# A change to a kernel

A Trainium2 kernel in raw Bass. Each change is traced through the code before it is run; then its result is given, and at the end why.

## The inputs

From the reference program:

~~~python
D_MODEL = 1024
BATCH = 1
SEQ = 512
DEPTH = 2
GRID_W = 64
CTX_LEN = 256
D_MIX = D_MODEL
HEAD_DIM = 64
POOL_GROUPS = 4
POOL_WINDOWS = (2, 4, 8, 16)
POOL_DIM = D_MIX // 4
POOL_GROUP_DIM = POOL_DIM // POOL_GROUPS
NA_HEADS = (D_MIX - POOL_DIM) // 2 // HEAD_DIM
NA_DIM = NA_HEADS * HEAD_DIM
NA_KH = 8
NA_KW = 16
RET_HEADS = (D_MIX - POOL_DIM - NA_DIM) // HEAD_DIM
RET_DIM = RET_HEADS * HEAD_DIM
RET_CHUNK = 128
D_FF = 2816
CONV_W = 3
ROPE_BASE = 10000.0
ROT_QUARTER = HEAD_DIM // 4
EPS = 1e-6
NEG_INF = -1e30
IN_SIZES = (POOL_DIM, NA_DIM, NA_DIM, NA_DIM, RET_DIM, RET_DIM, RET_DIM, RET_DIM)
IN_DIM = sum(IN_SIZES)
SPLIT_POINTS = tuple(int(s) for s in np.cumsum(IN_SIZES)[:-1])
DEPTH_2 = 1
MEM_TOKENS = 256
MLA_HEADS = 8
MLA_NOPE = 64
MLA_ROPE = 32
MLA_V = 64
MLA_Q_RANK = 256
MLA_KV_RANK = 128
Q_BLOCK = 128
HY_WIDTH = D_MODEL - MLA_HEADS * MLA_V
HY_ORDER = 2
HY_DIRS = 2
HY_BANDS = 16
HY_EMB = 1 + 2 * HY_BANDS
HY_FFN = 64
HY_TARGET = 1e-2
OFF_Q = 0
def setup_inputs(seed=0):
    out = dict(first_inputs(seed))
    for name, value in second_inputs(seed + 1).items():
        if name != "x":
            out[name + "_2"] = value
    return out
def setup_inputs(seed=0):
    import zlib
    import numpy as np
    out = dict(_drawn_inputs(seed))
    spreads = {}
    factors = {'norm1_g': 3.088,
     'na_rpb': 8.0,
     'ret_gn_g': 7.065,
     'norm2_g': 2.959,
     'conv_b': 2.903,
     'q_norm_g_2': 3.444,
     'hy_freq_2': 5.769,
     'attn_out_g_2': 3.779,
     'hy_out_g_2': 3.539,
     'cross_norm_g_2': 8.0,
     'mem_norm_g_2': 8.0,
     'ffn_norm_g_2': 2.827,
     'b_route_group_2': 23.953,
     'b_route_expert_2': 14.23,
     'final_norm_g_2': 7.795}
    for name, (base, spread) in spreads.items():
        noise = np.random.default_rng([zlib.crc32(name.encode()), seed]).standard_normal(out[name].shape)
        drawn = base * np.exp(spread * noise) if base else spread * noise
        out[name] = __import__('jax').numpy.asarray(drawn.astype(out[name].dtype))
    for name, factor in factors.items():
        out[name] = (out[name] * factor).astype(out[name].dtype)
    return out
~~~

## The kernel

This version passes the check below. Parts that the changes do not touch are left out, as marked.

~~~python
import contextlib
import math
import numpy as np
import concourse.bass as bass
from concourse import mybir
from concourse.alu_op_type import AluOpType as ALU
F32 = mybir.dt.float32
F32R = mybir.dt.float32r
ACT = mybir.ActivationFunctionType
AX = mybir.AxisListType.X
P = 128
D = 1024
KT = D // P
S = 512
CTX = 256
T = S + CTX
DEPTH = 2
GRID_W = 64
NEG_INF = -1e30
EPS = 1e-6
HEAD = 64
HEADS = 6
WINDOWS = (2, 4, 8, 16)
D_FF = 2816
FT = D_FF // P
# ... lines 26 to 36 left out
POOL, NAQ, NAK, RQ, RK, GATE, NPX = 0, 2, 5, 8, 11, 14, 17
MQ, MKV, MKR, HY = 0, 2, 3, 4
def strip_plan():
# ... lines 40 to 44 left out
    modulation = [(("w_mod", l), r(D), r(c, c + 256)) for l in range(DEPTH) for c in range(0, 6 * D, 256)]
# ... lines 46 to 80 left out
        self.at, self.n = {}, 0
    def add(self, name, count):
        self.at[name] = self.n
# ... lines 84 to 97 left out
def pack_vectors(x):
# ... lines 99 to 120 left out
    bias = np.concatenate([x["b_route_group_2"][0], x["b_route_expert_2"][0]])
    put("route_b", np.broadcast_to(np.tile(bias, 4), (P, 144)))
    return out
def constants():
# ... lines 125 to 142 left out
    for q in range(P):
        first = q % 32 < 16
# ... lines 145 to 155 left out
    for q in range(64, 96):
        first = q < 80
# ... lines 158 to 177 left out
    w = np.full((P, 2), 2.0 / NFFT)
    w[0, 0] = 1.0 / NFFT
    rank = np.broadcast_to(np.arange(8, 0, -1)[None, :], (P, 8))
    earlier = p < np.arange(P)[None, :]
    slot = np.broadcast_to(SLOTS * np.arange(EXPERTS)[None, :], (P, EXPERTS))
    groups = (p % 32 == np.arange(2)[None, :]).astype(f)
# ... lines 184 to 201 stand in the diff
    stream = np.zeros((STRIPS, P, STRIP), np.float32)
    for i, ((name, l), rows, cols) in enumerate(PLAN):
        stream[i, :, :WIDTH[i]] = pack_strip(x[name][l], rows, cols)
    out["stream"] = stream
    experts = np.empty((EXPERTS, P, 3 * STRIP), np.float32)
    both = np.concatenate([x[name][0].reshape(EXPERTS, KT, P, 256) for name in ("w_gate_2", "w_up_2")], axis=3)
    experts[:, :, :2 * STRIP] = both.transpose(0, 2, 1, 3).reshape(EXPERTS, P, 2 * STRIP)
# ... lines 209 to 221 left out
class Signal:
    def __init__(self, nc, name):
        self.sem = nc.alloc_semaphore(name)
        self.base = self.n = 0
    def up(self, by=1):
        self.n += by
        return self.sem
    def at(self, k):
        return self.base + k
    def now(self):
        return self.base + self.n
# ... lines 233 to 235 left out
def settle(engine, instruction, signal):
    instruction.then_inc(signal.up(), 1)
    engine.wait_ge(signal.sem, signal.now())
class Unit:
    def __init__(self, need, weight, tiles, partitions, width, rows=None):
        self.need, self.weight, self.tiles, self.rows = need, weight, tiles, rows
        self.partitions, self.width = partitions, width
def tiles_in(width, *areas):
    return [a[:, i * width:(i + 1) * width] for a in areas for i in range(a.shape[1] // width)]
def pieces(width):
    return [(a, min(a + 512, width)) for a in range(0, width, 512)]
# ... lines 247 to 249 left out
class ModulationProducts:
    def __init__(self, b, first, count, bank, partial):
        self.b, self.first, self.count, self.partial = b, first, count, partial
        self.partial_ps, self.sums_ps = bank[:, 0:256], bank[:, 256:512]
        self.copied, self.summed = b.sig("partial_copied"), b.sig("partial_summed")
        self.ends = []
    def products(self, pe, n):
# ... lines 257 to 260 left out
        for half in range(2):
# ... lines 262 to 268 left out
    def copy(self, act, n):
        act.wait_ge(self.b.done.sem, self.ends[n])
        if n >= 2:
            act.wait_ge(self.summed.sem, self.summed.at(n - 1))
        act.activation(self.partial[n % 2], self.partial_ps, ACT.Copy).then_inc(self.copied.up(), 1)
    def sum(self, pe, n):
        pe.wait_ge(self.copied.sem, self.copied.at(n + 1))
        for t in range(2):
            c = 2 * (2 * n + t)
            mm = pe.matmul(self.sums_ps[:, c:c + 2], self.partial[n % 2][:, t * P:(t + 1) * P], self.b.sum_groups, start=True, stop=True)
        mm.then_inc(self.summed.up(), 1)
    def finish(self, dve):
        b, vstep = self.b, self.b.sig("vector_step")
        dve.wait_ge(self.summed.sem, self.summed.at(self.count))
        ps = self.sums_ps[:, 0:4 * self.count].rearrange("p (m s) -> p m s", s=2)
# ... lines 284 to 294 left out
class Builder:
    def __init__(self, nc, t, out):
# ... lines 297 to 299 left out
        def alloc(name, cols, twin=False):
            at = (nc.sbuf_base + 31) // 32 * 32
            area = nc.alloc_sbuf_tensor(name, [P, cols], F32)[:, :]
# ... lines 303 to 307 left out
        self.xn = alloc("xn", KT * T, twin=True)
# ... lines 309 to 315 left out
        self.small = alloc("small", 128)
        self.work = alloc("work", 10888, twin=True)
        self.ps = nc.alloc_psum_tensor("ps", [P, 4096], F32)[:, :]
        self.ident = self.base[:, 0:P]
        self.ones = self.base[:, P:2 * P]
        self.group = self.base[:, 2 * P:3 * P]
        self.freq_w = self.base[:, 3 * P:3 * P + 2]
        self.rank = self.base[:, 3 * P + 2:3 * P + 10]
        self.earlier = self.base[:, 3 * P + 10:4 * P + 10]
        self.first_slot = self.base[:, 4 * P + 10:4 * P + 42]
        self.token_number = self.base[:, 4 * P + 42:4 * P + 46]
        self.sum_groups = self.base[:, 4 * P + 46:4 * P + 48]
# ... lines 328 to 333 stand in the diff
        self.done = self.sig("product_done")
    def sig(self, name):
        if name not in self.signals:
            self.signals[name] = Signal(self.nc, name)
        return self.signals[name]
    @contextlib.contextmanager
    def stage(self):
        with self.nc.Block(no_gpsimd_drain=True) as block:
            yield block
        for s in self.signals.values():
            s.close()
# ... lines 345 to 347 left out
    def bank(self, b, width=512, rows=P, first=0):
        return self.ps[first:first + rows, b * 512:b * 512 + width]
    def load_strips(self, sp):
# ... lines 351 to 379 left out
        self.ahead = 2
# ... lines 381 to 385 left out
    def load(self, items):
        landed = self.sig("inputs_landed")
        with self.stage() as block:
            @block.scalar
            def _(act):
                for dst, src in items:
                    act.dma_start(dst, src).then_inc(landed.up(16), 16)
                act.wait_ge(landed.sem, landed.now())
    def norm(self, dst, src, kt, width, segments, tmp, load=(), ahead=None):
# ... lines 395 to 397 left out
        scaled, shifted, vstep = self.sig("scaled"), self.sig("shifted"), self.sig("vector_step")
# ... lines 399 to 404 left out
        with self.stage() as block:
            @block.scalar
            def _(act):
# ... lines 408 to 410 left out
                for k in range(kt):
# ... lines 412 to 414 left out
                    if k == min(3, kt - 1):
                        for n, value, low, high in views:
                            self.strip(act, n)
                            act.activation(high, value, ACT.Copy).then_inc(strip_high.up(), 1)
                act.wait_ge(summed.sem, summed.at(kt // pair))
                act.activation(rstd, mean, ACT.Sqrt, scale=1.0 / (kt * P), bias=EPS).then_inc(rooted.up(), 1)
                done = 0
                for k in range(kt):
                    for a, b, gain, shift in segments:
                        done += 1
                        if shift is not None:
                            act.wait_ge(scaled.sem, scaled.at(done))
                            act.activation(dst(k)[:, a:b], dst(k)[:, a:b], ACT.Identity, bias=shift(k)).then_inc(shifted.up(), 1)
                if load:
                    act.wait_ge(landed.sem, landed.now())
            @block.tensor
            def _(pe):
                for j in range(kt // pair):
                    before = paired if pair == 2 else squared
                    pe.wait_ge(before.sem, before.at(j + 1))
                    for a, b in pieces(width):
                        mm = pe.matmul(mean[:, a:b], self.ones, sq[2 * j % 4][:, a:b], start=j == 0, stop=j == kt // pair - 1)
                    mm.then_inc(summed.up(), 1)
# ... lines 438 to 453 left out
    def project(self, units, strips, finish, sources, banks_each=1):
        first = len(self.freed_at)
# ... lines 456 to 459 left out
        ahead, self.ahead = self.ahead, 0
# ... lines 461 to 511 left out
            def _(sp):
                self.load_strips(sp)
# ... lines 514 to 535 left out
    def attention(self, heads, nq, width, depth, q, k, bias, v, outs, scale, tmp, modulation=None):
        nk = width // P
        scored, tk = self.sig("scored"), self.sig("max_taken")
        exped, normed, turned = self.sig("exponentials"), self.sig("normalised"), self.sig("turned")
        copied, valued, stored = self.sig("turned_copied"), self.sig("valued"), self.sig("stored")
        vstep, bias_in = self.sig("vector_step"), self.sig("bias_landed")
        n_out = len(outs(0))
        pbuf = [tmp[:, i * width:(i + 1) * width] for i in range(3)]
        at = 3 * width
        pt = [tmp[:, at + i * nk * nq * P:at + (i + 1) * nk * nq * P].rearrange("p (k q) -> p k q", k=nk) for i in range(2)]
        at += 2 * nk * nq * P
        gt = [tmp[:, at + i * 960:at + (i + 1) * 960] for i in range(2)]
        stat = self.small[:, 0:16].rearrange("p (a b) -> p a b", a=4)
        units = heads * nq
# ... lines 550 to 553 left out
        share = [range(u * modulation.count // units, (u + 1) * modulation.count // units) if modulation else () for u in range(units)]
        with self.stage() as block:
# ... lines 556 to 600 left out
                def _(pool):
                    for h in range(heads):
                        if h >= 2:
                            pool.wait_ge(tk.sem, tk.at((h - 1) * nq))
                        pool.dma_start(gt[h % 2], bias(h)).then_inc(bias_in.up(16), 16)
                        pool.wait_ge(bias_in.sem, bias_in.now())
            @block.sync
            def _(sp):
                self.load_strips(sp)
            @block.vector
            def _(dve):
                def top(u):
# ... lines 613 to 633 left out
                def store(h):
                    for n in range(n_out):
                        m = h * n_out + n
                        dve.wait_ge(valued.sem, valued.at(m + 1))
                        dst = outs(h)[n]
                        r0, rows = dst.base_partition(), dst.shape[0]
                        dve.tensor_copy(dst, opsum[m % len(opsum)][r0:r0 + rows, 0:nq * P]).then_inc(stored.up(), 1)
# ... lines 641 to 652 left out
            def _(act):
                def exponentials(u):
                    b = u % 4
                    act.wait_ge(tk.sem, tk.at(u + 1))
                    if not bias and u >= 3:
                        act.wait_ge(turned.sem, turned.at(u - 2))
                    src, s = (pbuf[u % 3], 1.0) if bias else (spsum[u % score_buffers], scale)
                    act.activation(pbuf[u % 3], src, ACT.Exp, bias=stat[:, 1, b:b + 1], scale=s,
                                   accum_out=stat[:, 2, b:b + 1]).then_inc(exped.up(), 1)
# ... lines 662 to 671 left out
    def _turn_copy(self, act, u, nq, nk, turned, copied, valued, n_out, pt, tpsum):
        h, i = divmod(u, nq)
        if i == 0 and h >= 2:
            act.wait_ge(valued.sem, valued.at((h - 1) * n_out))
        act.wait_ge(turned.sem, turned.at(u + 1))
        act.activation(pt[h % 2][:, :, i * P:(i + 1) * P], tpsum.rearrange("p (k q) -> p k q", k=nk), ACT.Copy).then_inc(copied.up(), 1)
    def start(self):
        landed, done = self.sig("inputs_landed"), self.sig("conditioned")
        zeroed = self.sig("zeroed")
        with self.stage() as block:
            @block.sync
            def _(sp):
                self.load_strips(sp)
            @block.scalar
            def _(act):
                for dst, src in ((self.vec, self.t["vectors"]), (self.base, self.t["base"])):
                    act.dma_start(dst, src).then_inc(landed.up(16), 16)
                act.dma_start(self.h, self.t["tokens"]).then_inc(self.sig("tokens_landed").up(16), 16)
                act.wait_ge(landed.sem, landed.now())
                act.wait_ge(zeroed.sem, zeroed.at(1))
                act.activation(self.cond[:, :, 0:2], self.v("c", 0, 16).rearrange("p (k s) -> p k s", s=2), ACT.Silu).then_inc(done.up(), 1)
                act.wait_ge(done.sem, done.now())
            @block.vector
            def _(dve):
                dve.memset(self.cond, 0.0).then_inc(zeroed.up(), 1)
    def modulation(self):
        work = ModulationProducts(self, 0, MOD_FIRST, self.bank(0), tiles_in(256, self.work[:, 0:512]))
        with self.stage() as block:
            @block.tensor
            def _(pe):
                for n in range(MOD_FIRST):
                    work.products(pe, n)
                work.sum(pe, MOD_FIRST - 1)
            @block.sync
            def _(sp):
                self.load_strips(sp)
            @block.scalar
            def _(act):
                for n in range(MOD_FIRST):
                    work.copy(act, n)
                act.wait_ge(self.sig("tokens_landed").sem, 16)
            @block.vector
            def _(dve):
                work.finish(dve)
    def segments(self, l, which, need_ctx=True):
# ... lines 717 to 721 left out
    def input_projection(self, l, need_ctx):
        xn = self.xn.rearrange("p (k t) -> p k t", k=KT)
        px = self.big[:, 0:NPX * T].rearrange("p (n t) -> p n t", n=NPX)
        pv = self.big[:, NPX * T:NPX * T + 6 * 768].rearrange("p (n c) -> p n c", n=6)
        self.px, self.pv = px, pv
        units, dst = [], []
        for m in range(NPX):
            width = T if need_ctx or NAK <= m < RQ or RK <= m < GATE else S
            units.append(Unit([m // 2], halves(m), range(KT), P, width))
            dst.append(px[:, m, 0:width])
        for c in range(3):
            for n in range(6):
                units.append(Unit([9 + c], lambda w, j: w[0].rearrange("p (k c) -> p k c", k=KT)[:, j, :], range(KT), P, 256,
                                  slice(n * P, (n + 1) * P)))
                dst.append(pv[:, n, c * 256:(c + 1) * 256])
# ... lines 737 to 742 stand in the diff
        px, y = self.px, self.xn.rearrange("p (k t) -> p k t", k=KT)
        w = self.work
# ... lines 745 to 750 stand in the diff
        landed = self.sig("inputs_landed")
        step, ready = [self.sig("pool_step"), self.sig("vector_step")], [self.sig("pooled_0"), self.sig("pooled_1")]
        done = self.sig("product_done")
        def windows(eng, n):
            settle(eng, eng.memset(buf[n][0], 0.0), step[n])
            for a, b, o in runs:
                settle(eng, eng.tensor_copy(buf[n][0][:, o:o + b - a], px[:, n, a:b]), step[n])
            lo, hi = 1, width
            settle(eng, eng.tensor_tensor(buf[n][1][:, 1:width], buf[n][0][:, 0:width - 1], buf[n][0][:, 1:width], ALU.add), step[n])
            for level in range(2 + 2 * n):
                dst = buf[n][(level + 1) % 4]
                if level > 0:
                    src, half = buf[n][level % 4], 2 ** (level - 1)
# ... lines 764 to 767 left out
                if group >= 0:
                    r = slice(64 * group, 64 * group + 64)
                    for a, b, o in runs:
                        settle(eng, eng.tensor_tensor(buf[n][4][r, a:b], dst[r, o:o + b - a], inv[r, n, a:b], ALU.mult), step[n])
            for a, b, o in runs:
                eng.tensor_tensor(buf[n][4][:, a:b], buf[n][4][:, a:b], px[:, n, a:b], ALU.subtract).then_inc(ready[n].up(), 1)
        with self.stage() as block:
            @block.sync
            def _(sp):
# ... lines 777 to 782 stand in the diff
                windows(pool, 0)
            @block.vector
            def _(dve):
                dve.wait_ge(landed.sem, landed.at(16))
                windows(dve, 1)
                for n in range(2):
                    dve.wait_ge(done.sem, done.at(n + 1))
                    for a, b, o in runs:
                        dve.tensor_scalar(y[:, n, a:b], self.ps[:, n * 1024 + a:n * 1024 + b], self.v(("pool_scale", l), n), None, ALU.mult)
# ... lines 792 to 801 left out
    def rotate(self):
        px = self.px
        tmp = [self.work[:, i * S:(i + 1) * S] for i in range(2)]
        tiles = [RQ, RQ + 1, RQ + 2, RK, RK + 1, RK + 2]
        self._rotate([px[:, m, 0:S] for m in tiles], P, self.rope_table, tmp)
    def _rotate(self, tiles, rows, table, tmp):
        r = slice(0, rows)
        cos, sin, swap = table[:, 0:S], table[:, S:2 * S], table[:, 2 * S:2 * S + P]
        done, turned, cosined = self.sig("product_done"), self.sig("sines_taken"), self.sig("cosines_taken")
        with self.stage() as block:
            @block.tensor
            def _(pe):
                for i, t in enumerate(tiles):
                    if i >= 8:
                        pe.wait_ge(turned.sem, turned.at(i - 7))
                    pe.matmul(self.ps[r, i % 8 * 512:i % 8 * 512 + S], swap[r, r], t, start=True, stop=True).then_inc(done.up(), 1)
            @block.gpsimd
            def _(pool):
                for i, t in enumerate(tiles):
                    pool.wait_ge(done.sem, done.at(i + 1))
                    pool.tensor_tensor(t, t, cos[r, :], ALU.mult).then_inc(cosined.up(), 1)
            @block.vector
            def _(dve):
                for i, t in enumerate(tiles):
                    dve.wait_ge(done.sem, done.at(i + 1))
                    settle(dve, dve.tensor_tensor(tmp[i % 2][r, :], self.ps[r, i % 8 * 512:i % 8 * 512 + S], sin[r, :], ALU.mult), turned)
                    dve.wait_ge(cosined.sem, cosined.at(i + 1))
# ... lines 829 to 847 stand in the diff
            return slice(64 * (h % 2), 64 * (h % 2) + 64)
        self.attention(
            HEADS, 2, CTX, 1,
            q=lambda h, i: [px[rows(h), NAQ + h // 2, S + i * P:S + (i + 1) * P]],
            k=lambda h: [[(0, CTX, px[rows(h), NAK + h // 2, S:T])]],
            bias=None,
            v=lambda h, j, n: pv[:, 4 + j, h * 64:(h + 1) * 64],
            outs=lambda h: [y[rows(h), 2 + h // 2, S:T]],
            scale=HEAD ** -0.5, tmp=self.work)
    def retention(self, l, need_ctx):
        px, pv, y = self.px, self.pv, self.xn.rearrange("p (k t) -> p k t", k=KT)
        w = self.work
        at = [0]
# ... lines 861 to 869 left out
        at[0] = 644
        mask, qtab = take(HEADS, P), take(2, 3, P)
        kd, cd = take(2, HEADS), take(2, 3)
        at[0] = 2208
# ... lines 874 to 881 left out
        landed, vstep, argued = self.sig("inputs_landed"), self.sig("vector_step"), self.sig("argued")
        powered, masked, scored = self.sig("powered"), self.sig("masked"), self.sig("scored")
        turned, decayed, updated = self.sig("turned"), self.sig("keys_decayed"), self.sig("state_updates")
        carried, queried = self.sig("states_carried"), self.sig("queries_decayed")
        weighed, valued, stored = self.sig("weighed"), self.sig("valued"), self.sig("stored")
        half = [slice(0, 64), slice(64, 128)]
# ... lines 888 to 890 left out
        tps = [self.bank(6, 384), self.bank(7, 384)]
        sps = [self.bank(6), self.bank(7)]
        cps = [self.bank(4, 256), self.bank(5, 256)]
        yps = [self.bank(0), self.bank(1)]
        ycps = [self.bank(2, 256), self.bank(3, 256)]
        chunks = [(c, c * P) for c in range(4)] + ([(4, S), (5, S + P)] if need_ctx else [])
        with self.stage() as block:
            @block.sync
            def _(sp):
                sp.dma_start(table, self.t["ramp"]).then_inc(landed.up(16), 16)
            @block.tensor
            def _(pe):
                def turn(n):
# ... lines 904 to 909 left out
                    mm.then_inc(turned.up(), 1)
# ... lines 911 to 922 left out
                def scores(p):
# ... lines 924 to 933 left out
                    mm.then_inc(scored.up(), 1)
                def values(p):
# ... lines 936 to 938 left out
                    if p >= 2:
                        pe.wait_ge(stored.sem, stored.at(p - 1))
# ... lines 941 to 981 left out
            def _(pool):
                pool.wait_ge(powered.sem, powered.at(5))
                pool.tensor_tensor(mask, mask, diag.unsqueeze(1).to_broadcast([P, HEADS, P]), ALU.add).then_inc(masked.up(), 1)
                for p in range(3):
# ... lines 986 to 989 left out
                    for d in range(2):
                        ins = pool.tensor_tensor(qd[p % 2][d][:, 0:qw].rearrange("p (c i) -> p c i", c=n),
# ... lines 992 to 995 left out
            def _(dve):
                dve.wait_ge(landed.sem, landed.at(16))
                for h in range(HEADS):
                    ins = dve.tensor_scalar(arg[:, h, :], fwd, self.v(("decay_f", l), h), None, ALU.mult)
# ... lines 1000 to 1029 left out
                def store(p):
                    dve.wait_ge(valued.sem, valued.at(p + 1))
                    ins = dve.tensor_copy(y[:, 5 + p, 0:S], yps[p % 2])
                    if need_ctx:
                        ins = dve.tensor_copy(y[:, 5 + p, S:T], ycps[p % 2])
                    ins.then_inc(stored.up(), 1)
# ... lines 1036 to 1054 left out
        px, y = self.px, self.xn.rearrange("p (k t) -> p k t", k=KT)
        width = T if need_ctx else S
# ... lines 1057 to 1061 left out
        varied, rooted, vstep, gated = self.sig("varied"), self.sig("rooted"), self.sig("vector_step"), self.sig("gated")
# ... lines 1063 to 1099 left out
        width = segments[-1][1]
        units = [Unit([m // 2], halves(m), range(KT), P, width) for m in range(KT)]
# ... lines 1102 to 1109 left out
        self.project(units, 4, finish, banks_each=2, sources=[(src(k)[:, 0:width], self.work[:, k * width:(k + 1) * width]) for k in range(KT)])
# ... lines 1111 to 1115 left out
        xn = self.xn.rearrange("p (k t) -> p k t", k=KT)
        width = T if need_ctx else S
        g = self.big[:, 0:FT * width].rearrange("p (m t) -> p m t", m=FT)
        self.g = g
        self.ahead = 0
# ... lines 1121 to 1126 left out
        done, copied, convolved = self.sig("product_done"), self.sig("copied"), self.sig("convolved")
        silued, zeroed, vstep, gated = self.sig("silued"), self.sig("zeroed"), self.sig("vector_step"), self.sig("gated")
# ... lines 1129 to 1135 left out
        first = len(self.freed_at)
# ... lines 1137 to 1143 left out
            def _(pool):
                pool.memset(w[:, 0:4 * 772], 0.0).then_inc(zeroed.up(), 1)
# ... lines 1146 to 1164 left out
            def _(sp):
                self.load_strips(sp)
# ... lines 1167 to 1223 left out
        width = T if need_ctx else S
        g, segments = self.g, self.gates(l, 5, need_ctx)
        units = [Unit([2 * m, 2 * m + 1], lambda w, j: w[j // 11].rearrange("p (k c) -> p k c", k=FT // 2)[:, j % 11, :], range(FT), P, width)
                 for m in range(KT)]
        def finish(eng, i, ps):
            for a, b, gate in segments:
                ins = eng.scalar_tensor_tensor(out=self.h[:, i, a:b], in0=ps[:, a:b], scalar=gate(i), in1=self.h[:, i, a:b],
                                               op0=ALU.mult, op1=ALU.add)
            return ins
# ... lines 1233 to 1236 left out
        xn = self.xn.rearrange("p (k t) -> p k t", k=KT)
# ... lines 1238 to 1247 left out
        width = T if need_ctx else S
# ... lines 1249 to 1253 left out
    def xns(self, n, width, col=0):
# ... lines 1255 to 1261 left out
        settle(eng, eng.scalar_tensor_tensor(out=arg, in0=k, scalar=-two_pi_hi, in1=arg, op0=ALU.mult, op1=ALU.add), vstep)
        settle(eng, eng.scalar_tensor_tensor(out=arg, in0=k, scalar=-two_pi_lo, in1=arg, op0=ALU.mult, op1=ALU.add), vstep)
        top = float(np.nextafter(np.float32(math.pi), np.float32(0)))
        return eng.tensor_scalar(arg, arg, top, -top, ALU.min, ALU.max)
    def hyena_inputs(self):
        xn = self.xn
# ... lines 1268 to 1282 left out
        done, vstep, ready, sined = self.sig("product_done"), self.sig("vector_step"), self.sig("reduced"), self.sig("sined")
        with self.stage() as block:
            @block.tensor
            def _(pe):
                pe.matmul(self.ps[0:64, 0:S], self.v("w1", 0, 64)[0:33, :], feats[0:33, 0:S], start=True, stop=True).then_inc(done.up(), 1)
                pe.wait_ge(sined.sem, sined.at(2))
                pe.matmul(self.ps[0:64, 512:512 + S], self.v("w2", 0, 64)[0:64, :], h[0][0:64, :], start=True, stop=True).then_inc(done.up(), 1)
            @block.vector
            def _(dve):
                dve.memset(h[1][64:65, :], 1.0)
                for i in range(2):
                    r = slice(0, 64)
                    dve.wait_ge(done.sem, done.at(i + 1))
                    settle(dve, dve.tensor_scalar(h[i][r, :], self.ps[r, i * 512:i * 512 + S], f(i)[r, :], f(2 + i)[r, :], ALU.add, ALU.mult), vstep)
                    self.sine(dve, h[i][r, :], k[r, :], vstep).then_inc(ready.up(), 1)
            @block.scalar
            def _(act):
                act.activation(decay, decay, ACT.Abs).then_inc(sined.up(), 1)
                for i in range(2):
                    act.wait_ge(ready.sem, ready.at(i + 1))
                    act.activation(h[i][0:64, :], h[i][0:64, :], ACT.Sin).then_inc(sined.up(), 1)
        exped, multiplied = self.sig("exponentials"), self.sig("multiplied")
        units = [(t, c) for t in range(4) for c in range(4)]
        with self.stage() as block:
            @block.tensor
            def _(pe):
                for u, (t, c) in enumerate(units):
                    if u >= 8:
                        pe.wait_ge(multiplied.sem, multiplied.at(u - 7))
                    pe.matmul(self.bank(u % 8), h[1][0:65, t * P:(t + 1) * P], filt[0:65, c * S:(c + 1) * S], start=True, stop=True).then_inc(done.up(), 1)
            @block.scalar
            def _(act):
                for u, (t, c) in enumerate(units):
                    if u >= 2:
                        act.wait_ge(multiplied.sem, multiplied.at(u - 1))
                    act.activation(ex[u % 2], decay[:, c * S:(c + 1) * S], ACT.Exp, scale=minus_time[:, t:t + 1]).then_inc(exped.up(), 1)
            @block.vector
            def _(dve):
                for u, (t, c) in enumerate(units):
                    dve.wait_ge(done.sem, done.at(u + 1))
                    dve.wait_ge(exped.sem, exped.at(u + 1))
                    dve.tensor_tensor(taps[:, t, c * S:(c + 1) * S], self.bank(u % 8), ex[u % 2], ALU.mult).then_inc(multiplied.up(), 1)
# ... lines 1325 to 1366 left out
        xn = self.xns(KT, S)
        p2 = self.bigs(0, 16, S)
        self.p2 = p2
        units = []
# ... lines 1371 to 1374 left out
        def finish(eng, i, ps):
            n = 96 if i == MKR else P
            return eng.tensor_copy(p2[0:n, i, :], ps)
        self.project(units, 8, finish, sources=[(xn[:, k, :], self.work[:, 6144 + k * S:6144 + (k + 1) * S]) for k in range(KT)])
# ... lines 1379 to 1382 left out
        done, vstep, conv, turned = self.sig("product_done"), self.sig("vector_step"), self.sig("convolved"), self.sig("turned")
        copied, centre = self.sig("copied"), self.sig("centred")
# ... lines 1385 to 1418 left out
        tmp = [self.work[:, 6144 + i * S:6144 + (i + 1) * S] for i in range(4)]
# ... lines 1420 to 1460 left out
        squared, rooted, normed = self.sig("squared"), self.sig("rooted"), self.sig("normalised")
# ... lines 1462 to 1464 left out
            def _(act):
                for t in range(4):
                    act.activation(tmp[t], z[t], ACT.Square, accum_out=ss[:, t:t + 1]).then_inc(squared.up(), 1)
                act.wait_ge(squared.sem, squared.at(4))
                act.activation(rs, ss, ACT.Sqrt, scale=1.0 / S, bias=EPS).then_inc(rooted.up(), 1)
# ... lines 1470 to 1479 left out
            def _(pe):
                pe.wait_ge(normed.sem, normed.at(4))
                for i in range(4):
                    for t in range(4):
                        mm = pe.transpose(self.bank(i)[:, t * P:(t + 1) * P], z[t][:, i * P:(i + 1) * P], self.ident)
                    mm.then_inc(turned.up(), 1)
# ... lines 1486 to 1495 left out
        units, dst = [], []
# ... lines 1497 to 1505 left out
        def finish(eng, i, ps):
            if eng is self.nc.scalar:
                return eng.activation(dst[i], ps, ACT.Copy)
            return eng.tensor_copy(dst[i], ps)
        self.project(units, 2, finish, sources=[(p2[:, m, :], self.work[:, i * S:(i + 1) * S]) for i, m in enumerate((MQ, MQ + 1, MKV))])
        tmp = [self.work[:, i * S:(i + 1) * S] for i in range(2)]
# ... lines 1512 to 1514 left out
            def _(dve):
                for h in range(MLA_HEADS):
                    dve.tensor_copy(kk[64:96, h, :], p2[64:96, MKR, :])
        def rows(h):
            return slice(64 * (h % 2), 64 * (h % 2) + 64)
# ... lines 1520 to 1529 left out
        xn = self.xns(KT, S)
# ... lines 1531 to 1535 left out
        units, dst = [], []
# ... lines 1537 to 1560 left out
        xn = self.xns(KT, S)
        w = self.work[:, 9600:9888].rearrange("p (k c) -> p k c", k=KT)
        tokens = self.work[:, 0:4 * D].rearrange("p (t c) -> p t c", t=4)
        tmp = self.work[:, 4 * D:9088]
        at = [0]
# ... lines 1566 to 1571 left out
        one_g, ex, picked = take(4, 4), take(4, 4), take(4, 32)
        e_in, one_1, one_2, rest, weight = take(4, 8), take(4, 8), take(4, 8), take(4, 8), take(4, 8)
        comb, chosen_1, chosen_2, chosen, position = take(4, 32), take(4, 32), take(4, 32), take(4, 32), take(4, 32)
        top, total, v1, v2, p1, p2, m = (take(4) for _ in range(7))
        pos, crowd = take(4), take(4)
        self.share = self.small[:, 64:72]
# ... lines 1578 to 1585 left out
        done, vstep, exped, ready = self.sig("product_done"), self.sig("vector_step"), self.sig("exponentials"), self.sig("argued")
# ... lines 1587 to 1715 left out
            def _(sp):
                self.sparse.load_first(sp)
                sp.wait_ge(token_copied.sem, token_copied.at(4))
                sp.dma_start(self.tokens_dram.rearrange("(t p) c -> p t c", p=P), tokens).then_inc(stored.up(16), 16)
                sp.wait_ge(copied.sem, copied.at(1))
                sp.dma_start(self.comb_dram, comb_t[0:32, :]).then_inc(stored.up(16), 16)
                sp.wait_ge(stored.sem, stored.at(32))
# ... lines 1723 to 1728 left out
            def _(sp):
                with sp.If(flag(sp) == 0):
                    sparse.sync(sp)
                with sp.Else():
                    dense.sync(sp)
            @block.tensor
            def _(pe):
                with pe.If(flag(pe) == 0):
                    sparse.tensor(pe)
                with pe.Else():
                    dense.tensor(pe)
            @block.scalar
            def _(act):
                with act.If(flag(act) == 0):
                    sparse.scalar(act)
                with act.Else():
                    dense.scalar(act)
            @block.vector
            def _(dve):
                with dve.If(flag(dve) == 0):
                    sparse.vector(dve)
                with dve.Else():
                    dense.vector(dve)
            @block.gpsimd
            def _(pool):
                with pool.If(flag(pool) == 0):
                    sparse.gpsimd(pool)
                with pool.Else():
                    dense.gpsimd(pool)
# ... lines 1758 to 1767 left out
            def _(pe):
                for t in range(4):
                    for k in range(KT):
                        mm = pe.transpose(ps[t][:, k * P:(k + 1) * P], self.x[:, k, t * P:(t + 1) * P], self.ident)
                    mm.then_inc(turned.up(), 1)
# ... lines 1773 to 1796 left out
            def _(sp):
                sp.dma_start(gain, self.t["last_gain"]).then_inc(landed.up(16), 16)
                for t in range(4):
                    sp.wait_ge(ready.sem, ready.at(t + 1))
                    sp.dma_start(self.out[t * P:(t + 1) * P, :], y[:, t, :]).then_inc(stored.up(16), 16)
                sp.wait_ge(stored.sem, stored.at(64))
# ... lines 1803 to 1817 left out
class DenseExperts:
    turns = EXPERTS // 2
    def __init__(self, b):
# ... lines 1821 to 1828 left out
        self.gu_landed = [nc.alloc_semaphore(f"dense_gate_up_landed_{i}") for i in range(2)]
        self.dn_landed = [nc.alloc_semaphore(f"dense_down_landed_{i}") for i in range(2)]
        self.comb_landed = [nc.alloc_semaphore(f"combine_landed_{i}") for i in range(2)]
        self.cleared = nc.alloc_semaphore("dense_shares_cleared")
        (self.up_done, self.silued, self.hidden_done, self.down_done, self.added, self.weighed) = (
            nc.alloc_semaphore("dense_" + n) for n in ("up_done", "silu_done", "hidden_done", "down_done", "added", "silu_weighed"))
# ... lines 1835 to 1912 left out
class SparseExperts:
    turns = EXPERTS // 4
    def __init__(self, b):
# ... lines 1916 to 1928 left out
        self.gu_landed = [nc.alloc_semaphore(f"gate_up_landed_{i}") for i in range(4)]
        self.dn_landed = [nc.alloc_semaphore(f"down_landed_{i}") for i in range(4)]
# ... lines 1931 to 2050 left out
~~~

## The check

Each version is built for the chip and then run in the instruction-level simulator with its race detector on. The run must end, and the outputs must be finite and agree with the reference within bounds. A version can fail by a data race, a semaphore race, a deadlock, NaN or inf, wrong values, a read of memory that it has not written, or a refusal by the build. The simulator fills memory that was never written with NaN and refuses most reads of bytes that still belong to an earlier tile. The race detector takes semaphore waits and drains, with what follows from them, as order. Queue order serves between TensorE's matmuls and transposes, except in the row-tile case below; on another engine it does not order a compute instruction's write after an earlier compute instruction's read, whatever the distance. It also counts as data races, when nothing orders them, two engines on one PSUM bank and 32-partition quadrant, reads included; two matmuls from different row tiles of one tiling mode into one bank and quadrant; and two Pool instructions in which different Q7 cores both read or both write the same 16 partitions, the cores being counted from each operand's start partition. A wait on an engine's compute instruction covers its earlier compute instructions. Most reads of SBUF or PSUM bytes last written under another tensor's name are refused, padding included.

## Change 1, to the kernel above

~~~diff
--- before.py
+++ after.py
@@ -184,18 +184,22 @@
     out["base"] = np.concatenate([np.eye(P), np.ones((P, P)), group, w, rank, earlier, slot, p + P * np.arange(4)[None, :], groups], axis=1)
     return {k: np.ascontiguousarray(v.astype(np.float32)) for k, v in out.items()}
 BASE_COLS = 4 * P + 48
+WINDOW = (0, 1, 3, 4)
+def by_columns(area):
+    return area.rearrange("p (h r c) -> p r h c", h=8, r=8)
 def pack_bias(rpb):
-    qc = np.arange(GRID_W)
-    start = np.clip(qc - 8, 0, GRID_W - 16)
-    kc = np.arange(GRID_W)
-    valid = (kc[None, :] >= start[:, None]) & (kc[None, :] < start[:, None] + 16)
-    dc = np.clip(kc[None, :] - qc[:, None] + 15, 0, 30)
-    out = np.full((DEPTH, HEADS, 2, GRID_W, 15, GRID_W), NEG_INF, np.float32)
-    for a in range(2):
-        for s in range(1, 15):
-            picked = rpb[:, :, s - a][:, :, dc]
-            out[:, :, a, :, s, :] = np.where(valid, picked, np.float32(NEG_INF))
-    return out.reshape(DEPTH * HEADS, P, 15 * GRID_W)
+    out = np.empty((DEPTH, 3, 4, 2, P, 256), np.float32)
+    for i in range(4):
+        q, k = np.arange(P), np.arange(256)
+        qc, qr = 8 * (2 * i + q // 64) + q % 8, q % 64 // 8
+        kc, kr = 8 * (WINDOW[i] + k // 64) + k % 8, k % 64 // 8
+        start = np.clip(qc - 8, 0, GRID_W - 16)
+        valid = (kc[None, :] >= start[:, None]) & (kc[None, :] < start[:, None] + 16)
+        dc = np.clip(kc[None, :] - qc[:, None] + 15, 0, 30)
+        dr = kr[None, :] - qr[:, None] + 7
+        picked = np.where(valid, rpb[:, :, dr, dc], np.float32(NEG_INF))
+        out[:, :, i] = picked.reshape(DEPTH, 3, 2, P, 256)
+    return out.transpose(0, 1, 2, 4, 3, 5).reshape(DEPTH * 12, P, 512)
 def lay_out(x):
     x = {k: np.asarray(v) for k, v in x.items()}
     out = dict(constants())
@@ -328,6 +332,7 @@
         self.cond = self.work[:, 10632:10888].rearrange("p (k s) -> p k s", k=KT)
         self.x = self.h[:, :, 0:S]
         self.issued = 0
+        self.value_rows = [nc.dram_tensor(f"value_rows_{l}", [S, 384], F32, kind="Internal").ap() for l in range(DEPTH)]
         self.ahead = 0
         self.freed_at = []
         self.landed = [nc.alloc_semaphore(f"strip_landed_{i}") for i in range(RING)]
@@ -737,6 +742,11 @@
         def finish(eng, i, ps):
             if eng is self.nc.scalar:
                 return eng.activation(dst[i], ps, ACT.Copy)
+            if NAQ <= i < RQ:
+                ins = eng.tensor_copy(by_columns(dst[i][:, 0:S]), ps[:, 0:S].rearrange("p (r h c) -> p r h c", r=8, h=8))
+                if units[i].width > S:
+                    ins = eng.tensor_copy(dst[i][:, S:T], ps[:, S:T])
+                return ins
             return eng.tensor_copy(dst[i], ps)
         self.project(units, 12, finish, banks_each=2, sources=[(xn[:, k, :], self.work[:, k * T:(k + 1) * T]) for k in range(KT)])
     def pooling(self, l, need_ctx):
@@ -745,6 +755,7 @@
         inv = w[:, 0:2 * T].rearrange("p (n t) -> p n t", n=2)
         lead, gap = 8, 16
         self.rope_table, table_landed = self.xn[:, 5 * T:5 * T + 1152], self.sig("table_landed")
+        self.between, shifted = self.xn[:, 5 * T + 1152:8 * T].rearrange("p (n c) -> p n c", n=3), self.sig("values_shifted")
         width = lead + S + gap + CTX + lead
         buf = [[w[:, 2 * T + (5 * n + j) * width:2 * T + (5 * n + j + 1) * width] for j in range(5)] for n in range(2)]
         runs = [(0, S, lead), (S, T, lead + S + gap)] if need_ctx else [(0, S, lead)]
@@ -777,6 +788,17 @@
                 sp.dma_start(inv, self.t["pool"].rearrange("p (n t) -> p n t", n=2)).then_inc(landed.up(16), 16)
                 sp.dma_start(self.rope_table, self.t["rope"]).then_inc(table_landed.up(16), 16)
                 sp.wait_ge(table_landed.sem, table_landed.now())
+            @block.scalar
+            def _(act):
+                rows = self.value_rows[l]
+                act.dma_start(rows.rearrange("(n p) c -> p n c", p=P), self.pv[:, 0:4, 0:384]).then_inc(shifted.up(16), 16)
+                act.wait_ge(shifted.sem, shifted.now())
+                eights = rows.rearrange("(r h c) f -> h r c f", r=8, h=8)
+                for h in range(7):
+                    tile = self.pv[:, h // 2, 0:384] if h % 2 == 0 else self.between[:, h // 2, :]
+                    for side in range(2):
+                        act.dma_start(tile[64 * side:64 * side + 64, :], eights[h + side]).then_inc(shifted.up(16), 16)
+                act.wait_ge(shifted.sem, shifted.now())
             @block.gpsimd
             def _(pool):
                 pool.wait_ge(landed.sem, landed.at(16))
@@ -829,19 +851,144 @@
                     dve.tensor_tensor(t, t, tmp[i % 2][r, :], ALU.add)
     def neighbourhood(self, l):
         px, pv, y = self.px, self.pv, self.xn.rearrange("p (k t) -> p k t", k=KT)
-        def rows(h):
-            return slice(64 * (h % 2), 64 * (h % 2) + 64)
+        w = self.work
         modulation = None
         if l == 0:
             modulation = ModulationProducts(self, MOD_FIRST, MOD_STRIPS - MOD_FIRST, self.bank(7), tiles_in(256, self.xn[:, 5 * T:5 * T + 512]))
-        self.attention(
-            HEADS, 4, T, 1,
-            q=lambda h, i: [px[rows(h), NAQ + h // 2, i * P:(i + 1) * P]],
-            k=lambda h: [[(a, b, px[rows(h), NAK + h // 2, a:b]) for a, b in pieces(T)]],
-            bias=lambda h: self.t["bias"][l * HEADS + h],
-            v=lambda h, j, n: pv[:, j, h * 64:(h + 1) * 64],
-            outs=lambda h: [y[rows(h), 2 + h // 2, 0:S]],
-            scale=HEAD ** -0.5, tmp=self.work, modulation=modulation)
+        scored, tk = self.sig("scored"), self.sig("max_taken")
+        exped, inverted, normed = self.sig("exponentials"), self.sig("sums_inverted"), self.sig("normalised")
+        turned, copied, valued, stored = self.sig("turned"), self.sig("turned_copied"), self.sig("valued"), self.sig("stored")
+        vstep, bias_in, zeroed = self.sig("vector_step"), self.sig("bias_landed"), self.sig("zeroed")
+        units, ahead = 12, 4
+        pbuf = w[:, 0:3072].rearrange("p (u e k) -> p u e k", u=3, e=2)
+        pt = w[:, 3072:5120].rearrange("p (u e t q) -> p u e t q", u=2, e=2, t=4)
+        gt = w[:, 5120:9216].rearrange("p (u e k) -> p u e k", u=ahead, e=2)
+        stat = self.small[:, 0:24].rearrange("p (u a e) -> p u a e", u=4, a=3)
+        half = [slice(0, 64), slice(64, 128)]
+        sps = [[self.bank(2 * i + e) for e in range(2)] for i in range(2)]
+        tps = [self.bank(4 + e) for e in range(2)]
+        yps = [self.bank(6 + i) for i in range(1 if modulation else 2)]
+        local = [[pv[:, 0], pv[:, 1]], [self.between[:, 0], self.between[:, 1]], [self.between[:, 1], self.between[:, 2]], [pv[:, 2], pv[:, 3]]]
+        share = [range(u * modulation.count // units, (u + 1) * modulation.count // units) if modulation else () for u in range(units)]
+        with self.stage() as block:
+            @block.tensor
+            def _(pe):
+                def scores(u):
+                    p, i = divmod(u, 4)
+                    if u >= 2:
+                        pe.wait_ge(tk.sem, tk.at(2 * (u - 1)))
+                    a = 64 * WINDOW[i]
+                    for out, first in ((slice(0, 256), a), (slice(256, 512), S)):
+                        for e in range(2):
+                            mm = pe.matmul(sps[u % 2][e][:, out], px[half[e], NAQ + p, i * P:(i + 1) * P], px[half[e], NAK + p, first:first + 256],
+                                           start=True, stop=True)
+                    mm.then_inc(scored.up(), 1)
+                def turn(u):
+                    for e in range(2):
+                        pe.wait_ge(normed.sem, normed.at(2 * u + e + 1))
+                        if u >= 1:
+                            pe.wait_ge(copied.sem, copied.at(2 * u + e - 1))
+                        for t in range(4):
+                            mm = pe.transpose(tps[e][:, t * P:(t + 1) * P], pbuf[:, u % 3, e, t * P:(t + 1) * P], self.ident)
+                        mm.then_inc(turned.up(), 1)
+                def values(u):
+                    p, i = divmod(u, 4)
+                    pe.wait_ge(copied.sem, copied.at(2 * u + 2))
+                    if i == 0 and p >= len(yps):
+                        pe.wait_ge(stored.sem, stored.at(p - len(yps) + 1))
+                    for t, v in enumerate(local[i] + [pv[:, 4], pv[:, 5]]):
+                        for e in range(2):
+                            h = 2 * p + e
+                            mm = pe.matmul(yps[p % len(yps)][half[e], i * P:(i + 1) * P], v[:, h * 64:(h + 1) * 64], pt[:, u % 2, e, t, :],
+                                           start=i == 0 and t == 0, stop=i == 3 and t == 3)
+                    mm.then_inc(valued.up(), 1)
+                scores(0)
+                scores(1)
+                for u in range(units):
+                    if u + 2 < units:
+                        scores(u + 2)
+                    for n in share[u][0:2]:
+                        modulation.products(pe, n)
+                    turn(u)
+                    for n in share[u][2:]:
+                        modulation.products(pe, n)
+                    if u >= 1:
+                        values(u - 1)
+                if modulation:
+                    modulation.sum(pe, modulation.count - 1)
+                values(units - 1)
+            @block.sync
+            def _(sp):
+                self.load_strips(sp)
+            @block.gpsimd
+            def _(pool):
+                pool.memset(gt[:, :, :, 256:512], 0.0).then_inc(zeroed.up(), 1)
+                for u in range(units):
+                    pool.wait_ge(inverted.sem, inverted.at(u + 1))
+                    for e in range(2):
+                        pool.tensor_scalar(pbuf[:, u % 3, e, :], pbuf[:, u % 3, e, :], stat[:, u % 4, 2, e:e + 1], None, ALU.mult).then_inc(normed.up(), 1)
+            @block.vector
+            def _(dve):
+                def top(u):
+                    dve.wait_ge(scored.sem, scored.at(u + 1))
+                    dve.wait_ge(bias_in.sem, bias_in.at(16 * (u + 1)))
+                    if u >= 3:
+                        dve.wait_ge(turned.sem, turned.at(2 * (u - 2)))
+                    for e in range(2):
+                        dve.scalar_tensor_tensor(out=pbuf[:, u % 3, e, :], in0=sps[u % 2][e], scalar=HEAD ** -0.5, in1=gt[:, u % ahead, e, :],
+                                                 op0=ALU.mult, op1=ALU.add).then_inc(vstep.up(), 1)
+                    for e in range(2):
+                        dve.wait_ge(vstep.sem, vstep.now() - 1 + e)
+                        dve.reduce_max(stat[:, u % 4, 0, e:e + 1], pbuf[:, u % 3, e, :], AX, negate=True).then_inc(tk.up(), 1)
+                def invert(u):
+                    dve.wait_ge(exped.sem, exped.at(2 * u + 2))
+                    dve.reciprocal(stat[:, u % 4, 2, :], stat[:, u % 4, 1, :]).then_inc(inverted.up(), 1)
+                def store(p):
+                    dve.wait_ge(valued.sem, valued.at(4 * p + 4))
+                    dve.tensor_copy(y[:, 2 + p, 0:S].rearrange("p (r h c) -> p h r c", r=8, h=8),
+                                    yps[p % len(yps)].rearrange("p (h r c) -> p h r c", h=8, r=8)).then_inc(stored.up(), 1)
+                dve.wait_ge(zeroed.sem, zeroed.at(1))
+                top(0)
+                top(1)
+                for u in range(units):
+                    invert(u)
+                    if u + 2 < units:
+                        top(u + 2)
+                    if u % 4 == 1 and u >= 4:
+                        store(u // 4 - 1)
+                store(2)
+                if modulation:
+                    modulation.finish(dve)
+            @block.scalar
+            def _(act):
+                def bias(u):
+                    act.dma_start(gt[:, u % ahead, :, 0:256], self.t["bias"][12 * l + u].rearrange("p (e k) -> p e k", e=2)).then_inc(bias_in.up(16), 16)
+                def exponentials(u):
+                    for e in range(2):
+                        act.wait_ge(tk.sem, tk.at(2 * u + e + 1))
+                        act.activation(pbuf[:, u % 3, e, :], pbuf[:, u % 3, e, :], ACT.Exp, bias=stat[:, u % 4, 0, e:e + 1],
+                                       accum_out=stat[:, u % 4, 1, e:e + 1]).then_inc(exped.up(), 1)
+                    if u + ahead < units:
+                        bias(u + ahead)
+                def copies(u):
+                    if u >= 2:
+                        act.wait_ge(valued.sem, valued.at(u - 1))
+                    for e in range(2):
+                        act.wait_ge(turned.sem, turned.at(2 * u + e + 1))
+                        act.activation(pt[:, u % 2, e], tps[e].rearrange("p (t q) -> p t q", t=4), ACT.Copy).then_inc(copied.up(), 1)
+                act.wait_ge(zeroed.sem, zeroed.at(1))
+                for u in range(ahead):
+                    bias(u)
+                exponentials(0)
+                exponentials(1)
+                for u in range(units):
+                    for n in share[u][0:2]:
+                        modulation.copy(act, n)
+                    copies(u)
+                    if u + 2 < units:
+                        exponentials(u + 2)
+                    for n in share[u][2:]:
+                        modulation.copy(act, n)
     def context_attention(self):
         px, pv, y = self.px, self.pv, self.xn.rearrange("p (k t) -> p k t", k=KT)
         def rows(h):
~~~

### Trace

1. Hunks in order.
- `pack_bias` becomes [24, 128, 512]; `WINDOW` and `by_columns` are new.
- The Builder gains DRAM tensors `value_rows_{l}` [512, 384].
- `input_projection.finish` permutes the columns of tiles NAQ to RQ-1.
- `pooling` gains `self.between` (xn columns 5T+1152 to 8T), signal `values_shifted`, and a scalar program of DMAs.
- `neighbourhood` is rewritten: 12 units, banks 0-3 scores, 4-5 transposes, 6-7 values. It uses `work` columns 0-9216, `small` 0-24, and signals `bias_landed`, `sums_inverted`, `zeroed` and others.

2. Do bias and window agree? Position h*64+r*8+c holds token r*64+h*8+c. Tile i=1 has query columns 16-31 and needs key columns 8 to 38; WINDOW 1 gives 8 to 39. Tile i=2 needs 24 to 54; WINDOW 3 gives 24 to 55. Tile 0 needs 0 to 22 and has 0 to 31. Tile 3 needs 40 to 63 and has 32 to 63. `dr` runs 0 to 14. The transpose yields index 12*l+4p+i, which matches `self.t["bias"][12 * l + u]`. The values are right.

3. Does the permuting copy reach every tile? `if eng is self.nc.scalar` returns an unpermuted copy. The engine choice sits in left-out lines 514 to 535. The `p2` finish calls `eng.tensor_copy` without a scalar branch under a similar `project` call, which points to the vector engine. Both access patterns are [P, 8, 8, 8], and the context part goes through a second copy on the same engine, so the returned instruction covers both.

4. Pooling DMAs. The write of `pv[:, 0:4, 0:384]` to `rows` counts to 16 and is awaited. Then 14 loads follow, and the wait is for 16+224=240, the full total, so no partial count is used. h=0 fills pv[0] with groups 0,1; h=1 fills between[0] with 1,2; h=6 fills pv[3] with 6,7. `local` picks 0-3, 1-4, 3-6, 4-7, as the windows ask. `between` starts after the 1152 columns of the rope table and is 3*384 wide, ending at 8T; pooling writes y tiles 0 and 1 only. The destination is [64, 384] and the source [8, 8, 384]: element counts agree (24576), but the shapes differ, and the Trainium skill does not say whether the builder balances them. This stays a small risk.

5. PSUM in neighbourhood. `scores` uses row tiles 0-63 and 64-127, yet e selects a different bank (2*(u%2)+e), so two row tiles never share one. scores(2) waits tk 2, after both reads of unit 0. `values` writes halves 0-63 and 64-127 of one bank; start is set only at i=0, t=0 for each half. The Trainium skill's PSUM page puts the clear at bank × written quadrants, so the halves are independent, and later columns find clear bits and overwrite. With modulation, bank 7 belongs to it and `yps` is bank 6 alone; values(4) waits stored 1.

6. Deadlock? On PE, values(4) sits in trip u=5, after scores(7) and turn(5). DVE trip 5 does invert(5), top(7), store(0). top(7) needs scored 8 (issued earlier in PE trip 5), turned 10 (trip 4) and bias 7 (issued after exponentials(3)). store(0) needs valued 4, from values(3) in PE trip 4. ACT copies(5) needs valued 4 likewise. At the end, turn(11) is followed by values(10), the modulation sum and values(11); copies(11) needs valued 10, from values(9). No cycle shows; the hidden part of `products` is not judged.

7. SBUF hazards. `pbuf[u%3]`: top(3) waits turned 2, so unit 0 is transposed. Exp waits tk 2u+e+1, after that half's max. The pool waits `inverted`, which follows exped 2u+2; PE waits `normed`. The vstep waits of now-1 and now cover the two scalar_tensor_tensor results. stat slot 2 for u=4 is rewritten after turned 4, hence after the pool's unit 0. `pt[u%2]` is rewritten after valued u-1. `gt` ends at 9216, below `cond` at 10632.

8. The bias stream. ACT runs `for u in range(ahead): bias(u)` with ahead=4, and each call does `.then_inc(bias_in.up(16), 16)` on the one semaphore `bias_landed`. No ACT wait separates them: four DMAs are in flight. DVE's top(0) waits `bias_in.at(16 * (u + 1))` = 16, top(1) waits 32, top(2) 48. Can 16 be reached without DMA 0 complete? The suspicion is that increments of DMAs 1 to 3 fill the count.

9. The Trainium skill's DMA page states that 16 engines post +1 each independently, that completion is not FIFO per issuing engine, and that two DMAs in flight sharing a semaphore let a wait for 16(k+1) pass before DMA k has landed. It asks for one semaphore per in-flight slot. Here 8 increments of DMA 0 and 8 of DMA 1 satisfy 16, while gt[0] is partly unwritten. Nothing else orders DMA 0 before top(0): `zeroed` concerns the memset only, and `scored` concerns PE. The removed code had `pool.wait_ge(bias_in.sem, bias_in.now())` after every DMA, and that wait left with the block.

10. Middle and last trips: bias(4) is issued after exponentials(0), while DMAs 1 to 3 may still be in flight, and top(4) waits 80. The slot reuse is ordered after DVE's reads of unit 0, because exponentials(0) waited tk 2. At top(11) the target 192 is the total, so only that last wait is unambiguous. Waits 16 through 176 may each be met by different increments.

11. Weighing. Arithmetic, PSUM use, slot reuse against the reads and the deadlock order hold on the printed lines. The shape mismatch of the reload DMA and the hidden engine choice are lesser uncertainties. The shared `bias_landed` semaphore with four outstanding DMAs and prefix waits is a definite ordering defect, met at DVE's first `top(0)`. The consequent unordered read of `gt` is the same fault seen as data. The forecast is a semaphore race.

Verdict before the run: it fails with a semaphore race (chance of passing: 9 in 100).

### Result

The version failed with a semaphore race.

~~~text
SemaphoreRace: DVE (I-2976) waits for semaphore $138 bias_landed >= 16, which can be met by Activation (I-3127) (incremented it to 16) and also by Activation (I-3130) (incremented it to 64): on hardware the wait may pass after either.
~~~

## Trying a fix

Steps 8 to 10 found this fault. The message pairs DVE (I-2976), waiting for `bias_landed` >= 16, with Activation I-3127 (reaches 16) and I-3130 (reaches 64): the first and fourth bias DMAs. Each `gt` slot needs its own semaphore, counted by use of that slot.

~~~diff
--- before.py
+++ after.py
@@ -859,6 +859,7 @@
         exped, inverted, normed = self.sig("exponentials"), self.sig("sums_inverted"), self.sig("normalised")
         turned, copied, valued, stored = self.sig("turned"), self.sig("turned_copied"), self.sig("valued"), self.sig("stored")
-        vstep, bias_in, zeroed = self.sig("vector_step"), self.sig("bias_landed"), self.sig("zeroed")
+        vstep, zeroed = self.sig("vector_step"), self.sig("zeroed")
         units, ahead = 12, 4
+        bias_in = [self.sig(f"bias_landed_{i}") for i in range(ahead)]
         pbuf = w[:, 0:3072].rearrange("p (u e k) -> p u e k", u=3, e=2)
         pt = w[:, 3072:5120].rearrange("p (u e t q) -> p u e t q", u=2, e=2, t=4)
@@ -932,5 +933,6 @@
                 def top(u):
                     dve.wait_ge(scored.sem, scored.at(u + 1))
-                    dve.wait_ge(bias_in.sem, bias_in.at(16 * (u + 1)))
+                    landed = bias_in[u % ahead]
+                    dve.wait_ge(landed.sem, landed.at(16 * (u // ahead + 1)))
                     if u >= 3:
                         dve.wait_ge(turned.sem, turned.at(2 * (u - 2)))
@@ -963,5 +965,5 @@
             def _(act):
                 def bias(u):
-                    act.dma_start(gt[:, u % ahead, :, 0:256], self.t["bias"][12 * l + u].rearrange("p (e k) -> p e k", e=2)).then_inc(bias_in.up(16), 16)
+                    act.dma_start(gt[:, u % ahead, :, 0:256], self.t["bias"][12 * l + u].rearrange("p (e k) -> p e k", e=2)).then_inc(bias_in[u % ahead].up(16), 16)
                 def exponentials(u):
                     for e in range(2):
~~~

Each slot semaphore sees 16, 32 and 48. The DMA for `u + 4` is issued after `exponentials(u)` waited for both maxima of unit u, hence after DVE's wait for that slot, so no count is ambiguous. Four more semaphores must fit, and the left-out allocations hide the total. A second fault in the rewritten stage may still be hidden, but the printed ordering of PSUM, `pbuf`, `stat` and `gt` looks sound. Chance of passing: 83 in 100.

The patched version passed the check.

The run confirms that the wait for the bias tiles is no longer ambiguous, that the added semaphores fit, and that no second fault shows in the rewritten stage; the patched version was not run on a chip. The patch cures the fault. It keeps all four loads in flight and gives up no part of the change. The counts 16, 32 and 48 are relative to each signal's base. The try says that each slot "needs" its own semaphore, which is too strong: waiting for each bias DMA before the next one is issued, as `attention` does, would also remove the ambiguity, with one load in flight. No other printed place needs the same mending.

## Why change 1 failed

The deciding rule is in the message (a wait that different increments can meet) and in the Trainium skill's DMA page, which asks for one semaphore per in-flight slot because early engine completions of a later DMA can fill the count before the earlier DMA has landed. Before the change, `pool.wait_ge(bias_in.sem, bias_in.now())` after each DMA in `attention` kept one load in flight at a time.

A chip could read stale bytes: the DMA page reports them on trn2 from this pattern, in one test program. This kernel on a chip: not run.

The trace in hindsight. The forecast was right, by the real cause. Steps 8 and 9 decided it.

The message shows only the wait for 16. What step 10 says of the waits 16 through 176 follows from the printed code: the next bias DMA is ordered neither after such a wait nor after the increments that it counts.

One sentence of step 9 is false: "The removed code had `pool.wait_ge(bias_in.sem, bias_in.now())` after every DMA, and that wait left with the block." The diff removes only the call of `self.attention` in `neighbourhood`; the wait stays in `attention`, and the new program does not use it. The finding does not rest on that sentence.

Step 3 rested on left-out lines 514 to 535, and step 4 left open the [64, 384] against [8, 8, 384] DMA shapes; step 6 set aside the hidden part of `products`. The patched version keeps those lines, so the pass settles these doubts as far as the simulator goes. The trace named no second fault beyond the unordered read of `gt`, which the patched version lacks.

To carry over. When a change issues several DMAs ahead into rotating slots, check for each wait that every increment it does not count is ordered after the wait or after the increments it counts. One semaphore per slot gives this when the slot's next DMA is issued only after the wait for the last one; on a shared semaphore, a wait for the total of all DMAs that may have been issued by then gives it too.
